# A change to a kernel

A Trainium2 kernel in raw Bass. Each change is traced through the code before it is run; then its result is given, and at the end why.

## The inputs

From the reference program:

~~~python
D_MODEL = 1024
BATCH = 1
SEQ = 512
DEPTH = 1
D_MIX = 2 * D_MODEL
D_POOL = D_MIX // 2
D_MLSTM = D_MIX - D_POOL
POOL_WINDOWS = (2, 4, 8, 16)
N_POOL_GROUPS = len(POOL_WINDOWS)
POOL_GROUP_DIM = D_POOL // N_POOL_GROUPS
N_HEADS = 4
HEAD_DIM = D_MLSTM // N_HEADS
QKV_BLOCK = 4
N_QKV_BLOCKS = D_MLSTM // QKV_BLOCK
CONV_WIDTH = 5
CHUNK = 128
N_DIRS = 2
EPS = 1e-6
NEG_INF = -1e30
DEPTH_2 = 2
N_MIXERS = 2
HEAD_DIM_2 = 64
ROPE_THETA = 10000.0
NORM_EPS = 1e-6
NSA_HEADS = 16
NSA_KV_HEADS = 4
CMP_LEN = 32
CMP_STRIDE = 16
CMP_HIDDEN = 256
SLC_LEN = 64
SLC_TOPK = 16
WIN_LEN = 512
FORCE_BONUS = 1e4
SLC_Q_CHUNK = 16
NSA_IN_DIM = NSA_HEADS * HEAD_DIM_2 + 6 * NSA_KV_HEADS * HEAD_DIM_2 + 3 * NSA_HEADS
SWA_HEADS = 16
SWA_KV_HEADS = 2
SWA_WINDOW = 128
SWA_IN_DIM = SWA_HEADS * HEAD_DIM_2 + 2 * SWA_KV_HEADS * HEAD_DIM_2
Q_BLOCK = 128
D_FF = 2816
CONV_WIDTH_2 = 3
N_A = (DEPTH_2 + 1) // 2
N_B = DEPTH_2 // 2
_drawn_inputs = setup_inputs
def setup_inputs(seed=0):
    out = dict(first_inputs(seed))
    for name, value in second_inputs(seed + 1).items():
        if name != "x":
            out[name + "_2"] = value
    return out
def setup_inputs(seed=0):
    import zlib
    import numpy as np
    out = dict(_drawn_inputs(seed))
    spreads = {}
    factors = {'conv_b': 3.187,
     'nsa_cmp_pe_2': 6.799,
     'nsa_gate_b_2': 3.787,
     'swa_b_qkv_2': 2.982,
     'swa_sinks_2': 59.28,
     'swa_b_o_2': 23.921,
     'ffn_conv_b_2': 3.977,
     'norm_mix_2': 6.056,
     'norm_ffn_2': 2.712,
     'norm_final_2': 7.768}
    for name, (base, spread) in spreads.items():
        noise = np.random.default_rng([zlib.crc32(name.encode()), seed]).standard_normal(out[name].shape)
        drawn = base * np.exp(spread * noise) if base else spread * noise
        out[name] = __import__('jax').numpy.asarray(drawn.astype(out[name].dtype))
    for name, factor in factors.items():
        out[name] = (out[name] * factor).astype(out[name].dtype)
    return out
~~~

## The kernel

This version passes the check below. Parts that the changes do not touch are left out, as marked.

~~~python
from contextlib import ExitStack
import numpy as np
import concourse.bass as bass
from concourse import mybir
F32 = mybir.dt.float32
F32R = mybir.dt.float32r
BF16 = mybir.dt.bfloat16
ALU = mybir.AluOpType
ACT = mybir.ActivationFunctionType
AX = mybir.AxisListType
P = 128
S = 512
NT = S // P
D = 1024
KT = D // P
EPS = 1e-6
# ... lines 17 to 22 left out
HQ = 16
DH = 64
NG = 4
CMP = 31
CP = 32
# ... lines 28 to 35 left out
W0, T0, _w, _t = {}, {}, 0, 0
for _name, _n in STAGES:
    W0[_name], T0[_name] = _w, _t
# ... lines 39 to 43 left out
X0, _x = {}, 0
for _name, _n in XST:
    X0[_name] = _x
    _x += _n
COLS, _c = {}, 0
# ... lines 49 to 52 left out
    COLS[_name] = _c
    _c += _n
NCOL = _c
# ... lines 56 to 59 left out
class Steps:
    def __init__(self, eng, sem):
        self.eng, self.sem, self.n, self.off = eng, sem, 0, 0
    def mark(self, ins):
        ins.then_inc(self.sem, 1)
        self.n += 1
        return self.n
    def wait(self, n=None):
        self.eng.wait_ge(self.sem, self.off + (self.n if n is None else n))
def build(nc, a):
    with ExitStack() as ctx:
        def sb(name, shape, dt=F32):
            return ctx.enter_context(nc.sbuf_tensor("sb_" + name, shape, dt))
        def sem(name):
            return ctx.enter_context(nc.semaphore(name))
        R = sb("resid", [P, KT, S])
        XH = sb("x_hi", [P, KT, S], F32R)
        XL = sb("x_lo", [P, KT, S], F32R)
# ... lines 78 to 80 left out
        cols = sb("cols", [P, NCOL])
        rows = sb("rows", [P, NROW])
        ident = sb("ident", [P, P])
        ones = sb("ones", [P, P])
# ... lines 85 to 87 left out
        rstd = sb("rstd", [P, S])
        small = sb("small", [P, 160])
        PS = ctx.enter_context(nc.psum_tensor("ps", [P, 8, S], F32))
        NA = 30712
        arena = sb("arena", [P, NA])
        def col(name, k=0):
            return cols[:, COLS[name] + k:COLS[name] + k + 1]
        def carve(at, *shape):
            n = int(np.prod(shape))
            v = arena[:, at:at + n]
            if len(shape) == 2:
                v = v.rearrange("p (a b) -> p a b", b=shape[1])
            if len(shape) == 3:
                v = v.rearrange("p (a b c) -> p a b c", b=shape[1], c=shape[2])
            if len(shape) == 4:
                v = v.rearrange("p (a b c d) -> p a b c d", b=shape[1], c=shape[2], d=shape[3])
            return v
# ... lines 105 to 124 left out
        ACOL = carve(o_nm + S, 8, DH)
# ... lines 126 to 132 left out
        SQ, RMS = carve(0, 2, S), carve(1024, S)
# ... lines 134 to 139 left out
        VS, VW = carve(o + 10240, NT, NG, 65), carve(o + 11280, NT, NG, 65)
        VN = 96
        v_rows = [arena[:, o + 10240 + 1040 * m:o + 10240 + 1040 * (m + 1) + VN - 65] for m in range(2)]
        v_pad = arena[:, o + 12320:o + 12352]
        o1 = o + 12352
        CW1 = [carve(o1 + 4096 * i, 16, 2 * P) for i in range(2)]
        OA = carve(o1, NT, 8, 2, DH)
        XB = [carve(o1 + 8192 + 2048 * i, 16, NG, CP) for i in range(2)]
        PE_ = carve(o1 + 8192, 2, 2, S)
        PT_ = carve(o1 + 10240, 2, 2, S)
        o2 = o1 + 12288
        CW2 = carve(o2, 2, 2, P)
        HID = [carve(o2 + 512 + 256 * i, 2, NG, CP) for i in range(2)]
# ... lines 153 to 158 stand in the diff
        PTC = [carve(o1 + 10240 + 512 * i, 4, P) for i in range(2)]
        assert o2 + 4416 <= NA
        MID = carve(o, FT, S)
        AP_ = carve(o + 11264, 2, S + 2)
# ... lines 163 to 166 left out
        nmx = small[:, 4:12].rearrange("p (a b) -> p a b", b=2)
        nmr = small[:, 12:20].rearrange("p (a b) -> p a b", b=2)
        esk = small[:, 20:28].rearrange("p (a b) -> p a b", b=2)
        ske = small[:, 28:36].rearrange("p (a b) -> p a b", b=2)
        rec = small[:, 36:44].rearrange("p (a b) -> p a b", b=2)
# ... lines 172 to 177 stand in the diff
        dn = sb("dn", [P, 4])
        consts_in = sem("consts_in")
        x_in = [sem(f"x_in{k}") for k in range(KT)]
        cols_in = sem("cols_in")
        raw_in = [sem(f"raw_in{i}") for i in range(RAW)]
        zero_set = sem("zero_set")
        hi_made = sem("hi_made")
        tile_split = sem("tile_split")
# ... lines 186 to 192 stand in the diff
        normed = sem("normed")
        down_added = sem("down_added")
        bd_ready = sem("bd_ready")
        pool_in = sem("pool_in")
        conv_ready, c_ready, mz_raw, mz_ready = sem("conv_ready"), sem("c_ready"), sem("mz_raw"), sem("mz_ready")
        pooled_ready, sz_ready, pool_mm, yp_ready = sem("pooled_ready"), sem("sz_ready"), sem("pool_mm"), sem("yp_ready")
        q_mm, q_out, vt_mm, vt_out, gate_mm, g16 = (sem(x) for x in ("q_mm", "q_out", "vt_mm", "vt_out", "gate_mm", "g16"))
        g_placed, f_rest, nm_ready, fm_ready, emt_ready, cols_mm, acol_ready = (
            sem(x) for x in ("g_placed", "f_rest", "nm_ready", "fm_ready", "emt_ready", "cols_mm", "acol_ready"))
        a_ready = sem("a_ready")
        m_bc, s_mm1, wd_ready, w_exp, p_ready, num_mm, num_out = (
            sem(x) for x in ("m_bc", "s_mm1", "wd_ready", "w_exp", "p_ready", "num_mm", "num_out"))
        var_ready, hstd, xhat, yt_mm, skip_ready, ym_ready = (
            sem(x) for x in ("var_ready", "hstd", "xhat", "yt_mm", "skip_ready", "ym_ready"))
        rope_in, kv_ready = sem("rope_in"), sem("kv_ready")
        tok_t, tok_out = sem("tok_t"), sem("tok_out")
        gt_raw, gt_ready = sem("gt_raw"), sem("gt_ready")
        xb_ready, hid_mm, hid_ready, cmp_mm, cmp_ready = (
            sem(x) for x in ("xb_ready", "hid_mm", "hid_ready", "cmp_mm", "cmp_ready"))
        cs_mm, cs_arg, cs_exp, cs_norm, cs_t, cs_tout, cs_o, cs_out = (
            sem(x) for x in ("cs_mm", "cs_arg", "cs_exp", "cs_norm", "cs_t", "cs_tout", "cs_o", "cs_out"))
        s_mm, nmax, p_exp, pt_mm, pt_d, pt_a, o_mm, o_done = (
            sem(x) for x in ("s_mm", "nmax", "p_exp", "pt_mm", "pt_d", "pt_a", "o_mm", "o_done"))
        oa_mm = sem("oa_mm")
        qb_raw, qb_ready = sem("qb_raw"), sem("qb_ready")
        ff_conv, ff_silu, mid_ready, down_mm = sem("ff_conv"), sem("ff_silu"), sem("mid_ready"), sem("down_mm")
        out_ready, out_done = sem("out_ready"), sem("out_done")
        block = ctx.enter_context(nc.Block())
        def psum(bank, n=S):
            return PS[:, bank, 0:n]
# ... lines 223 to 225 left out
        def _(sp):
            for k in range(KT):
                sp.dma_start(R[:, k, :], a["x"][:, k, :]).then_inc(x_in[k], 16)
# ... lines 229 to 240 left out
            for k in range(KT):
                sp.wait_ge(normed, KT + k + 1)
                sp.dma_start(a["out"][:, k, :], R[:, k, :]).then_inc(out_done, 16)
            sp.wait_ge(out_done, 16 * KT)
        @block.gpsimd
        def _(pool):
            def split(it, s, first=False):
                pool.wait_ge(raw_in[s], 16 * (it + 1))
                if not first:
                    pool.wait_ge(tile_used, 4 * it + (s - SPL + 1))
                nc.gpsimd.tensor_tensor(WH[:, s % SPL], raw[:, s], zero.unsqueeze(2).broadcast_to([P, KT, P]), ALU.add
                                        ).then_inc(hi_made, 1)
                pool.wait_ge(hi_made, 4 * it + (s + 1))
                nc.gpsimd.tensor_tensor(WL[:, s % SPL], raw[:, s], WH[:, s % SPL].bitcast(F32),
# ... lines 255 to 261 stand in the diff
                for s in range(RAW):
                    split(it, s)
            for s in range(NW % RAW):
                split(NW // RAW, s)
        @block.scalar
        def _(act):
            step = Steps(act, act_step)
            act.dma_start(cols[:], a["cols"]).then_inc(cols_in, 16)
            def constants():
                for dst, name in ((wqkv, "wqkv"), (bdm, "bdm"), (poolw, "pool_w"),
                                  (invc, "invc"), (wg, "wg"), (ident[:], "ident"), (rows[:], "rows"),
# ... lines 273 to 297 stand in the diff
            for j in range(KT):
                act.wait_ge(freed, 16 + j + 1)
                nc.scalar.activation(SZ[:, j], SZ[:, j], ACT.Silu).then_inc(sz_ready, 1)
            for j in range(KT):
                act.wait_ge(freed, 24 + j + 1)
                nc.scalar.activation(MZ[:, j], MZ[:, j], ACT.Silu).then_inc(mz_ready, 1)
            act.wait_ge(tile_used, W0["wo_pool"])
            for k in range(KT):
                act.wait_ge(yp_ready, k + 1)
                nc.scalar.copy(XH[:, k], SZ[:, k]).then_inc(xh_ready, 1)
            act.wait_ge(xl_ready, X0["wo_pool"] + KT)
# ... lines 309 to 323 left out
            step.wait()
            step.mark(nc.scalar.activation(t[64:128], t[64:128], ACT.Exp, scale=-1.0))
            step.wait()
            nc.scalar.activation(t[64:128], t[64:128], ACT.Ln, bias=1.0).then_inc(f_rest, 1)
            act.wait_ge(fm_ready, 1)
            nc.scalar.activation(gr[5][0:64], gr[4][0:64], ACT.Exp, scale=-1.0).then_inc(emt_ready, 1)
            act.wait_ge(acol_ready, 1)
            for h in range(HEADS):
                act.wait_ge(wd_ready, 2 * (h + 1))
                for j in range(NT):
                    for d in range(2):
# ... lines 335 to 337 left out
                        bias = ACOL[:, j, 32 * d + h:32 * d + h + 1]
# ... lines 339 to 341 left out
                        if others[1] > others[0]:
                            nc.scalar.activation(w[:, rest:rest + others[1] - others[0]],
                                                 PS[:, 6 + d, others[0]:others[1]], ACT.Exp, bias=bias)
                        nc.scalar.activation(w[:, dg:dg + P], WD[:, d, j], ACT.Exp, bias=bias).then_inc(w_exp, 1)
            for j in range(KT):
                nc.scalar.mul(C[:, j], C[:, j], col("skip", j)).then_inc(skip_ready, 1)
            act.wait_ge(var_ready, 1)
            nc.scalar.activation(rv[:], rv[:], ACT.Sqrt).then_inc(hstd, 1)
            act.wait_ge(tile_used, W0["wo_m"])
            for k in range(KT):
                act.wait_ge(ym_ready, k + 1)
                nc.scalar.copy(XH[:, k], MZ[:, k]).then_inc(xh_ready, 1)
# ... lines 354 to 361 stand in the diff
                                     ACT.Gelu_apprx_tanh).then_inc(hid_ready, 1)
            act.wait_ge(gt_raw, 1)
            nc.scalar.activation(GT, GT, ACT.Sigmoid).then_inc(gt_ready, 1)
            def c_exp(i):
# ... lines 366 to 400 left out
            def attention(units, v0, swa):
                def exps(v):
# ... lines 403 to 409 left out
                    nc.scalar.activation(PE_[:, v % 2, 0, 0:n], PS[:, 2 + 2 * (v % 2), 0:n], ACT.Exp,
                                         bias=nmr[:, v % 4, 0:1])
                    nc.scalar.activation(PE_[:, v % 2, 1, 0:n], PS[:, 3 + 2 * (v % 2), 0:n], ACT.Exp,
                                         bias=nmr[:, v % 4, 1:2]).then_inc(p_exp, 1)
# ... lines 414 to 425 left out
            def attention_out(stage, n0):
                act.wait_ge(tile_used, W0[stage])
                for c in range(KT):
                    act.wait_ge(oa_mm, n0 + c + 1)
                    nc.scalar.copy(XH[:, c], psum(2 + c % 2)).then_inc(xh_ready, 1)
            def ffn(layer):
# ... lines 432 to 435 left out
                x0, w0, wd = X0[f"down{layer}"], W0[f"gu{layer}"], W0[f"down{layer}"]
                for f in range(FT):
                    if f < 4:
                        act.wait_ge(tile_used, wd)
                    else:
                        act.wait_ge(tile_used, wd + f - 3)
                    act.wait_ge(mid_ready, layer * FT + f + 1)
# ... lines 443 to 455 stand in the diff
                bias = col("b_k") if j == 0 else col("b_q", j - 1) if j < 9 else col("b_v")
                nc.scalar.activation(b, b, ACT.Identity, bias=bias).then_inc(qb_ready, 1)
            act.wait_ge(tok_t, 6)
# ... lines 459 to 482 stand in the diff
                return (T0[stage] + j) % 2
# ... lines 484 to 490 stand in the diff
                        ins = nc.vector.scalar_tensor_tensor(R[:, k], psum(b), col(bias, k), R[:, k], ALU.add, ALU.add)
# ... lines 492 to 503 stand in the diff
                    BD[n], wqkv[:, n].unsqueeze(2).broadcast_to([P, KT, 32, 4]),
                    bdm.unsqueeze(1).unsqueeze(3).broadcast_to([P, KT, 32, 4]), ALU.mult))
            for dst, src in ((identb[:], ident[:]), (masks[:], masks32), (cmask[:], cmask32)):
# ... lines 507 to 511 left out
            step.wait()
            for j in range(KT):
                b = product("in", j)
                nc.vector.tensor_tensor(U[:, j, UPAD:UPAD + S], psum(b), rstd[:], ALU.mult).then_inc(freed, 1)
                dve.wait_ge(freed, j + 1)
                step.mark(nc.vector.tensor_scalar(C[:, j], U[:, j, 0:S], col("conv_w", j), col("conv_b", j), ALU.mult, ALU.add))
                for t in range(1, TAPS):
                    step.wait()
# ... lines 520 to 525 left out
            for j in range(KT):
# ... lines 527 to 532 left out
                nc.vector.tensor_tensor(x[:, 8:8 + S], psum(b), rstd[:], ALU.mult).then_inc(freed, 1)
                dve.wait_ge(freed, 8 + j + 1)
                src, dst, width, sh = x, s0, 536, 1
                while sh < w:
                    width -= sh
                    step.mark(nc.vector.tensor_tensor(dst[:, 0:width], src[:, 0:width], src[:, sh:sh + width], ALU.add))
                    step.wait()
                    src, dst, sh = dst, (s1 if dst is s0 else s0), 2 * sh
                step.mark(nc.vector.tensor_tensor(dst[:, 0:S], src[:, 8 - left:8 - left + S], invc[:, j // 2], ALU.mult))
                step.wait()
                nc.vector.tensor_tensor(pooled[:, j], dst[:, 0:S], x[:, 8:8 + S], ALU.subtract).then_inc(pooled_ready, 1)
            for j in range(KT):
                b = product("in", 16 + j)
                nc.vector.tensor_tensor(SZ[:, j], psum(b), rstd[:], ALU.mult).then_inc(freed, 1)
            dve.wait_ge(pooled_ready, KT)
            for j in range(KT):
                b = product("in", 24 + j)
                nc.vector.tensor_tensor(MZ[:, j], psum(b), rstd[:], ALU.mult).then_inc(freed, 1)
# ... lines 551 to 567 left out
            step.wait()
            step.mark(nc.vector.tensor_tensor_scan(F[0:32], one5[64:96], lf[64:96], 0.0, ALU.mult, ALU.add))
            step.mark(nc.vector.tensor_tensor_scan(F[32:64, ::-1], one5[96:128, ::-1], lf[96:128, ::-1], 0.0, ALU.mult, ALU.add))
            step.wait()
            nc.vector.tensor_tensor(A[0:64], PS[0:64, 6, :], F[0:64], ALU.subtract).then_inc(a_ready, 1)
# ... lines 573 to 576 left out
            step.wait()
            nc.vector.tensor_scalar(NM[0:64], M[0:64], -1.0, None, ALU.mult).then_inc(nm_ready, 1)
            nc.vector.tensor_tensor(FM[0:64], F[0:64], M[0:64], ALU.add).then_inc(fm_ready, 1)
# ... lines 580 to 584 left out
            def weights(h):
                for d in range(2):
                    dve.wait_ge(m_bc, 2 * h + d + 1)
                    nc.vector.tensor_tensor(WD[:, d], psum(6 + d).rearrange("p (j t) -> p j t", j=NT),
                                            masks[:, d].unsqueeze(1).broadcast_to([P, NT, P]), ALU.add).then_inc(wd_ready, 1)
# ... lines 590 to 600 left out
            def head_out(h):
                for i in range(NT):
                    for d in range(2):
# ... lines 604 to 608 left out
                        step.wait()
                        step.mark(nc.vector.tensor_tensor(dn[:, 1:2], PS[:, b, 256:257], dn[:, 0:1], ALU.max))
                        step.wait()
                        step.mark(nc.vector.reciprocal(dn[:, 2:3], dn[:, 1:2]))
                        step.wait()
# ... lines 614 to 621 left out
                    step.wait()
                    step.mark(nc.vector.bn_aggr(mv[:, 4 * h + i], bn6))
                    step.wait()
# ... lines 625 to 630 left out
            nc.vector.tensor_scalar(rv[:], mv[:, :, 1], EPS, None, ALU.add).then_inc(var_ready, 1)
            dve.wait_ge(hstd, 1)
            step.mark(nc.vector.reciprocal(rv[:], rv[:]))
            step.wait()
            for h in range(HEADS):
                for i in range(NT):
                    hh = H[:, i, HD * h:HD * (h + 1)]
                    nc.vector.tensor_scalar(hh, hh, mv[:, 4 * h + i, 0:1], rv[:, 4 * h + i:4 * h + i + 1],
                                            ALU.subtract, ALU.mult).then_inc(xhat, 1)
            for j in range(KT):
                dve.wait_ge(yt_mm, j + 1)
                dve.wait_ge(skip_ready, j + 1)
                dve.wait_ge(mz_ready, j + 1)
                step.mark(nc.vector.scalar_tensor_tensor(C[:, j], psum(2 + j % 2), col("mh", j), C[:, j], ALU.mult, ALU.add))
                step.wait()
# ... lines 646 to 667 stand in the diff
                if ropes[0]:
                    dve.wait_ge(rope_in, ropes[0])
                ropes[0] += 1
                step.mark(nc.vector.stream_shuffle(TS, src, swap))
                ins = nc.vector.scalar_tensor_tensor(TM, src, scale, c_, ALU.mult, ALU.mult)
# ... lines 673 to 676 left out
                step.wait()
                step.mark(nc.vector.scalar_tensor_tensor(TS, TS, scale, s_, ALU.mult, ALU.mult))
                step.wait()
                if signal is not None:
                    dve.wait_ge(signal, first)
                nc.vector.tensor_tensor(out, TM, TS, ALU.add).then_inc(rope_in, 1)
            def compression_input(kv, src):
                pe0 = COLS["pe_k" if kv == 0 else "pe_v"]
                for g in range(NG):
# ... lines 686 to 688 left out
                    for par in range(2):
                        for mh in range(2):
                            ins = nc.vector.tensor_tensor(
                                XB[kv][DH * par:DH * par + DH, 8 * mh:8 * mh + 8, g, 0:CMP],
                                tok[:, par, :, mh:mh + CMP],
                                pe[:, par, 8 * mh:8 * mh + 8].unsqueeze(2).broadcast_to([DH, 8, CMP]), ALU.add)
                            ins.then_inc(xb_ready, 1)
            t0 = T0["nsa"]
            for j, out in ((0, KC[:, 0]), (1, KC[:, 1])):
                rotary(psum(product("nsa", j)), csr, snr, out, 1.0, freed, t0 + j + 1)
            for j in range(2):
                nc.vector.tensor_tensor(VC[:, j], psum(product("nsa", 2 + j)), rstd[:], ALU.mult).then_inc(freed, 1)
            for n, out in enumerate((KS[:, 0], KS[:, 1], KW[:, 0], KW[:, 1])):
                rotary(psum(product("nsa", 4 + n)), csr, snr, out, 1.0, freed, t0 + 5 + n)
            dve.wait_ge(rope_in, 6)
# ... lines 704 to 712 stand in the diff
                if j >= 2:
                    dve.wait_ge(tok_t, j - 1)
                nc.vector.tensor_tensor((TS, TM)[j % 2], psum(b), rstd[:], ALU.mult).then_inc(freed, 1)
            def c_arg(i):
# ... lines 717 to 720 left out
                step.wait()
# ... lines 722 to 724 left out
                step.wait()
                step.mark(nc.vector.tensor_scalar(cst[:, 0], cst[:, 0], 1e20, None, ALU.min))
                step.wait()
# ... lines 728 to 737 left out
            def c_norm(i):
                dve.wait_ge(cs_exp, i + 1)
                step.mark(nc.vector.tensor_reduce(cst[:, 1], SX[i % 2], AX.X, ALU.add))
                step.wait()
                step.mark(nc.vector.tensor_scalar(cst[:, 1], cst[:, 1], 1e-30, None, ALU.max))
                step.wait()
                step.mark(nc.vector.reciprocal(cst[:, 2], cst[:, 1]))
                step.wait()
# ... lines 746 to 748 left out
                step.wait()
# ... lines 750 to 769 left out
            nc.vector.tensor_tensor(GT, psum(7).rearrange("p (t x) -> p t x", x=P)[:, :, 0:48],
                                    rows[:, 0:48].unsqueeze(1).broadcast_to([P, NT, 48]), ALU.add).then_inc(gt_raw, 1)
# ... lines 772 to 783 left out
            def attention(units, v0, swa):
                def maxima(v):
# ... lines 786 to 794 left out
                    step.wait()
# ... lines 796 to 798 left out
                    nc.vector.tensor_tensor(ske[:, v % 4], nmr[:, v % 4], nsk.rearrange("p (a b) -> p a b", a=2)[:, :, c],
                                            ALU.subtract).then_inc(qb_raw, 1)
# ... lines 801 to 807 left out
                def output(v):
# ... lines 809 to 811 left out
                    if swa:
                        dve.wait_ge(p_exp, v + 1)
                        step.mark(nc.vector.tensor_tensor(rec[:, 2], o_[:, :, DH], esk[:, v % 4], ALU.add))
                        step.wait()
# ... lines 816 to 818 left out
                    step.wait()
                    w = rec[:, 0]
                    if not swa:
                        g = GT[:, i].rearrange("p (g x) -> p g x", x=12)[:, 2 * (c // 4):2 * (c // 4) + 2, 3 * (c % 4) + 1 + m]
                        step.mark(nc.vector.tensor_tensor(rec[:, 1], rec[:, 0], g, ALU.mult))
                        step.wait()
# ... lines 825 to 846 left out
            def attention_out(stage, n0):
                for c in range(KT):
                    dve.wait_ge(oa_mm, n0 + c + 1)
                    lo(stage, c, psum(2 + c % 2))
            def ffn(layer):
# ... lines 852 to 855 left out
                step.wait()
                before = step.n
                with dve.Fori(0, FT // 2) as it:
                    step.off = 4 * it
                    for b in range(2):
                        w = [fcw[:, bass.ds(t * FT + b + 2 * it, 1)] for t in range(3)]
                        bias = fcb[:, bass.ds(b + 2 * it, 1)]
                        bank = (t0 + 2 * b) % 2
                        dve.wait_ge(tile_used, W0[st] + 4 * it + (2 * b + 1))
                        nc.vector.tensor_tensor(AP_[:, b, 2:2 + S], psum(bank), rstd[:], ALU.mult).then_inc(freed, 1)
                        dve.wait_ge(freed, t0 + 4 * it + (2 * b + 1))
                        step.mark(nc.vector.tensor_scalar(CV[:, b], AP_[:, b, 0:S], w[0], bias, ALU.mult, ALU.add))
                        step.wait()
                        step.mark(nc.vector.scalar_tensor_tensor(CV[:, b], AP_[:, b, 1:1 + S], w[1], CV[:, b], ALU.mult, ALU.add))
                        step.wait()
                        nc.vector.scalar_tensor_tensor(CV[:, b], AP_[:, b, 2:2 + S], w[2], CV[:, b], ALU.mult, ALU.add
                                                       ).then_inc(ff_conv, 1)
                        dve.wait_ge(tile_used, W0[st] + 4 * it + (2 * b + 2))
                        nc.vector.tensor_tensor(TU[:, b], psum(1 - bank), rstd[:], ALU.mult).then_inc(freed, 1)
                        dve.wait_ge(freed, t0 + 4 * it + (2 * b + 2))
# ... lines 876 to 879 left out
                for f in range(FT):
                    dve.wait_ge(xh_ready, X0[f"down{layer}"] + f + 1)
                    nc.vector.tensor_tensor(XL[:, f % 4], MID[:, f], XH[:, f % 4].bitcast(F32), ALU.subtract).then_inc(xl_ready, 1)
                for k in range(KT):
                    if k < KT - 1:
                        dve.wait_ge(down_mm, (KT - 1) * layer + k + 1)
                    else:
                        dve.wait_ge(tile_used, W0[f"down{layer}"] + FT)
# ... lines 888 to 897 stand in the diff
            t0 = T0["swa"]
            for j in range(10):
                b = product("swa", j)
                if j >= 2:
                    dve.wait_ge(rope_in, 14 + j - 1)
                nc.vector.tensor_tensor(TB[:, j % 2], psum(b), rstd[:], ALU.mult).then_inc(freed, 1)
                if j >= 1:
                    dve.wait_ge(qb_ready, j)
                    rotary(TB[:, (j - 1) % 2], cs, sn, KS[:, 0] if j == 1 else QN[:, j - 2],
# ... lines 907 to 926 stand in the diff
            def channel_major(stage, j, n, xname=None):
                w, t = W0[stage] + j, T0[stage] + j
                x = X0[xname or stage]
                wait_bank(t)
                pe.wait_ge(tile_split, w + 1)
                s = w % SPL
                for k in range(KT):
                    if j == 0:
                        pe.wait_ge(xh_ready, x + k + 1)
                        pe.wait_ge(xl_ready, x + k + 1)
                    out = psum(t % 2)
                    mm(out, WH[:, s, k], XH[:, k], start=(k == 0), stop=False)
                    mm(out, WH[:, s, k], XL[:, k], start=False, stop=False)
                    ins = mm(out, WL[:, s, k], XH[:, k], start=False, stop=(k == KT - 1))
                ins.then_inc(tile_used, 1)
            def linear(stage, n=KT, q=None):
# ... lines 943 to 949 stand in the diff
                    pe.wait_ge(tok_out, bank_free - 1)
                for i in range(NT):
                    ins = nc.tensor.transpose(PS[:, 7, P * i:P * (i + 1)], src[:, P * i:P * (i + 1)], ident[:])
                ins.then_inc(tok_t, 1)
            def head_scores(h):
                for j in range(NT):
                    if h >= 1:
                        pe.wait_ge(p_ready, 8 * (h - 1) + 2 * j + 2)
                    for e in range(2):
                        ins = mm(psum(2 + j), K1[:, 2 * h + e, P * j:P * (j + 1)], Q1[:, 2 * h + e], start=(e == 0), stop=(e == 1))
# ... lines 960 to 972 left out
            for j in range(KT + 1):
                if j < KT:
                    pe.wait_ge(c_ready, j + 1)
                    for n, src in enumerate((C[:, j], C[:, j], U[:, j, UPAD:UPAD + S])):
                        if j >= 1:
                            pe.wait_ge(q_out, 3 * (j - 1) + n + 1)
                        mm(psum(2 + n), BD[n][:, j].rearrange("p a b -> p (a b)"), src, start=True, stop=True).then_inc(q_mm, 1)
# ... lines 980 to 992 left out
            mm(psum(6), place_w[0:16], G16[0:16], start=True, stop=True).then_inc(g_placed, 1)
# ... lines 994 to 1031 left out
            for h in range(HEADS):
# ... lines 1033 to 1039 left out
                pe.wait_ge(freed, T0["wo_pool"] + POOL_TILES[h][-1] + 1)
                numerators(h)
            pe.wait_ge(xhat, 16)
            for j in range(KT):
                if j >= 2:
                    pe.wait_ge(ym_ready, j - 1)
                for i in range(NT):
# ... lines 1047 to 1053 stand in the diff
            for kv in range(2):
                for ht in range(2):
                    for m in range(16):
                        ins = mm(PS[:, 2 + kv, P * ht:P * (ht + 1)], CW1[kv][:, m, P * ht:P * (ht + 1)],
                                 XB[kv][:, m].rearrange("p g c -> p (g c)"), start=(m == 0), stop=(m == 15))
                ins.then_inc(hid_mm, 1)
            channel_major("nsa", 16, 21)
            pe.wait_ge(hid_ready, 2)
            for ht in range(2):
                ins = mm(PS[:, 4, 0:P], CW2[:, 0, ht], HID[0][:, ht].rearrange("p g c -> p (g c)"), start=(ht == 0), stop=(ht == 1))
# ... lines 1064 to 1125 left out
            pe.wait_ge(freed, T0["nsa_o"])
# ... lines 1127 to 1178 left out
            def attention_out(stage, n0, units):
                pe.wait_ge(o_done, units)
                for c in range(KT):
                    if c >= 2:
                        pe.wait_ge(xl_ready, X0[stage] + c - 1)
# ... lines 1184 to 1270 left out
def _layout(i):
# ... lines 1272 to 1279 left out
    kv = lambda n: nw[:, HQ * DH + 256 * n:HQ * DH + 256 * (n + 1)]
# ... lines 1281 to 1283 left out
    nsa = np.concatenate([kv(0)[:, k4], kv(1), kv(2)[:, k4], kv(4)[:, k4], nw[:, :HQ * DH][:, rot(head_nsa)],
                          gates, kv(3), kv(5)], 1)
    sw, sbias = f["swa_w_qkv_2"][0], f["swa_b_qkv_2"][0]
    swa = np.concatenate([sw[:, HQ * DH:HQ * DH + P][:, k2], sw[:, :HQ * DH][:, rot(head_swa)], sw[:, HQ * DH + P:]], 1)
# ... lines 1288 to 1338 left out
~~~

## The check

Each version is built for the chip and then run in the instruction-level simulator with its race detector on. The run must end, and the outputs must be finite and agree with the reference within bounds. A version can fail by a data race, a semaphore race, a deadlock, NaN or inf, wrong values, a read of memory that it has not written, or a refusal by the build. The simulator fills memory that was never written with NaN and refuses most reads of bytes that still belong to an earlier tile.

## Change 1, to the kernel above

~~~diff
--- before.py
+++ after.py
@@ -153,6 +153,7 @@
         HIDR = carve(o2 + 1024, NG, 2, 2 * CP)
         BDK = carve(o2 + 1536, 2, P)
         BDV = carve(o2 + 1792, 2, 4, DH)
+        RS1 = carve(o2 + 2304, S)
         TS, TM = carve(o2 + 3200, S), carve(o2 + 3712, S)
         GT = carve(o2 + 4224, NT, 48)
         SX = [carve(o1 + 8192 + 512 * i, HQ, CP) for i in range(2)]
@@ -172,6 +173,7 @@
         nsk = small[:, 44:60]
         cst = small[:, 60:108].rearrange("p (a b) -> p a b", b=16)
         bn6 = small[:, 108:114]
+        eps = small[:, 120:121]
         zero = sb("zero", [P, KT])[:, :]
         mv = sb("mv", [P, 16, 2])
         rv = sb("rv", [P, 16])
@@ -186,7 +188,8 @@
         tile_used = sem("tile_used")
         freed = sem("freed")
         xh_ready, xl_ready = sem("xh_ready"), sem("xl_ready")
-        sq_ready, sq_sum, rms_ready, std_ready = sem("sq_ready"), sem("sq_sum"), sem("rms_ready"), sem("std_ready")
+        sq_ready, sq_acc, sq_sum, std_ready = sem("sq_ready"), sem("sq_acc"), sem("sq_sum"), sem("std_ready")
+        gains_ready, ms_ready = sem("gains_ready"), sem("ms_ready")
         rstd_ready = sem("rstd_ready")
         dve_step = sem("dve_step")
         act_step = sem("act_step")
@@ -255,7 +258,8 @@
                                         ALU.subtract).then_inc(tile_split, 1)
             nc.gpsimd.memset(zero, 0.0).then_inc(zero_set, 1)
             nc.gpsimd.memset(ones[:], 1.0).then_inc(zero_set, 1)
-            pool.wait_ge(zero_set, 2)
+            nc.gpsimd.memset(eps, EPS).then_inc(zero_set, 1)
+            pool.wait_ge(zero_set, 3)
             for s in range(RAW):
                 split(0, s, first=s < SPL)
             with pool.Fori(1, NW // RAW) as it:
@@ -273,25 +277,30 @@
                                   (masks32, "masks"), (cmask32, "cmask"),
                                   (place_w[0:16], "place")):
                     act.dma_start(dst, a[name]).then_inc(consts_in, 16)
-            def norm(q, ready, gain=None, x=None, used=0, late=False):
-                if gain:
-                    if used:
-                        act.wait_ge(tile_used, used)
-                    for k in range(KT):
-                        act.wait_ge(*ready(k))
-                        nc.scalar.mul(XH[:, k], R[:, k], col(gain, k)).then_inc(xh_ready, 1)
-                if late:
-                    constants()
+            def square(q, k, ready=None):
+                if ready:
+                    act.wait_ge(*ready(k))
+                if k == 0 and q:
+                    act.wait_ge(rstd_ready, q)
+                if k >= 3:
+                    act.wait_ge(sq_acc, 7 * q + k - 2)
+                nc.scalar.activation(SQ[:, k % 2] if k else RMS, R[:, k], ACT.Square).then_inc(sq_ready, 1)
+            def times_gain(ready, gain, used=0):
+                if used:
+                    act.wait_ge(tile_used, used)
                 for k in range(KT):
-                    if not gain:
-                        act.wait_ge(*ready(k))
-                    if 8 * q + k >= 2:
-                        act.wait_ge(sq_sum, 8 * q + k - 1)
-                    nc.scalar.activation(SQ[:, k % 2], R[:, k], ACT.Square).then_inc(sq_ready, 1)
-                act.wait_ge(rms_ready, q + 1)
-                nc.scalar.activation(RMS, RMS, ACT.Sqrt).then_inc(std_ready, 1)
+                    act.wait_ge(*ready(k))
+                    nc.scalar.mul(XH[:, k], R[:, k], col(gain, k)).then_inc(xh_ready, 1)
+            def root(q):
+                act.wait_ge(sq_sum, q + 1)
+                nc.scalar.activation(RMS, psum(7), ACT.Sqrt, scale=1.0 / D, bias=eps).then_inc(std_ready, 1)
             act.wait_ge(cols_in, 16)
-            norm(0, lambda k: (x_in[k], 16), "g_in", late=True)
+            times_gain(lambda k: (x_in[k], 16), "g_in")
+            constants()
+            for k in range(KT):
+                square(0, k)
+            act.wait_ge(zero_set, 3)
+            root(0)
             for j in range(KT):
                 act.wait_ge(conv_ready, j + 1)
                 nc.scalar.activation(C[:, j], C[:, j], ACT.Silu).then_inc(c_ready, 1)
@@ -354,8 +363,22 @@
             act.wait_ge(xl_ready, X0["wo_m"] + KT)
             for dst, name in ((cs, "cos"), (sn, "sin"), (CW1[0], "cmp_w1k"), (CW1[1], "cmp_w1v"), (CW2, "cmp_w2")):
                 act.dma_start(dst, a[name]).then_inc(consts_in, 16)
-            norm(1, lambda k: (freed, T0["wo_m"] + k + 1))
-            norm(2, lambda k: (normed, k + 1), "g_mix0", used=W0["nsa"])
+            act.wait_ge(rstd_ready, 1)
+            act.wait_ge(gains_ready, 1)
+            def two_squares(k):
+                act.wait_ge(freed, T0["wo_m"] + k + 1)
+                if k >= 2:
+                    act.wait_ge(sq_acc, 7 + 2 * (k - 1))
+                nc.scalar.activation(SQ[:, 0] if k else RMS, R[:, k], ACT.Square).then_inc(sq_ready, 1)
+                nc.scalar.activation(SQ[:, 1] if k else rstd[:], R[:, k], ACT.Square, scale=col("g_out", k)
+                                     ).then_inc(sq_ready, 1)
+            for k in range(KT - 1):
+                two_squares(k)
+            times_gain(lambda k: (freed, T0["wo_m"] + k + 1), "g_mix0", W0["nsa"])
+            two_squares(KT - 1)
+            root(1)
+            act.wait_ge(ms_ready, 1)
+            nc.scalar.activation(RMS, RMS, ACT.Sqrt, scale=1.0 / D, bias=eps).then_inc(std_ready, 1)
             for kv in range(2):
                 act.wait_ge(hid_mm, kv + 1)
                 nc.scalar.activation(HID[kv], PS[:, 2 + kv, 0:2 * P].rearrange("p (a b c) -> p a b c", a=2, b=NG),
@@ -443,13 +466,21 @@
                     nc.scalar.copy(XH[:, f % 4], MID[:, f]).then_inc(xh_ready, 1)
             attention(NSA_UNITS, 0, False)
             attention_out("nsa_o", 0)
-            norm(3, lambda k: (freed, T0["nsa_o"] + k + 1), "g_ffn0", used=W0["gu0"])
+            done = lambda k: (freed, T0["nsa_o"] + k + 1)
+            for k in range(KT - 1):
+                square(3, k, done)
+            times_gain(done, "g_ffn0", W0["gu0"])
+            square(3, KT - 1)
+            root(3)
             ffn(0)
             act.wait_ge(mid_ready, FT)
             act.wait_ge(tile_used, W0["swa"])
             for dst, name in ((cs, "cos"), (sn, "sin")):
                 act.dma_start(dst, a[name]).then_inc(consts_in, 16)
-            norm(4, lambda k: (down_added, k + 1), "g_mix1", used=W0["swa"])
+            times_gain(lambda k: (down_added, k + 1), "g_mix1", W0["swa"])
+            for k in range(KT):
+                square(4, k)
+            root(4)
             for j in range(10):
                 act.wait_ge(freed, T0["swa"] + j + 1)
                 b = TB[:, j % 2]
@@ -459,24 +490,37 @@
             nc.scalar.copy(VS[:, :, 0:2, 0:DH], psum(7).rearrange("p (t g d) -> p t g d", t=NT, d=DH)).then_inc(tok_out, 1)
             attention(SWA_UNITS, len(NSA_UNITS), True)
             attention_out("swa_o", KT)
-            norm(5, lambda k: (freed, T0["swa_o"] + k + 1), "g_ffn1", used=W0["gu1"])
+            done = lambda k: (freed, T0["swa_o"] + k + 1)
+            for k in range(KT - 1):
+                square(5, k, done)
+            times_gain(done, "g_ffn1", W0["gu1"])
+            square(5, KT - 1)
+            root(5)
             ffn(1)
-            norm(6, lambda k: (down_added, KT + k + 1))
+            for k in range(KT):
+                square(6, k, lambda k: (down_added, KT + k + 1))
+            root(6)
         @block.vector
         def _(dve):
             step = Steps(dve, dve_step)
-            def norm(q, x=None, gain=None):
-                if gain:
-                    for k in range(KT):
-                        dve.wait_ge(xh_ready, X0[x] + k + 1)
-                        nc.vector.scalar_tensor_tensor(XL[:, k], R[:, k], col(gain, k), XH[:, k].bitcast(F32),
-                                                       ALU.mult, ALU.subtract).then_inc(xl_ready, 1)
-                if q == 2:
-                    dve.wait_ge(normed, KT)
-                dve.wait_ge(sq_sum, 8 * (q + 1))
-                nc.vector.tensor_scalar(RMS, psum(7), 1.0 / D, EPS, ALU.mult, ALU.add).then_inc(rms_ready, 1)
+            def split_rest(x, gain):
+                for k in range(KT):
+                    dve.wait_ge(xh_ready, X0[x] + k + 1)
+                    nc.vector.scalar_tensor_tensor(XL[:, k], R[:, k], col(gain, k), XH[:, k].bitcast(F32),
+                                                   ALU.mult, ALU.subtract).then_inc(xl_ready, 1)
+            def add_square(q, k):
+                dve.wait_ge(sq_ready, 8 * q + k + 1)
+                if 7 * q + k > 1:
+                    dve.wait_ge(sq_acc, 7 * q + k - 1)
+                nc.vector.tensor_tensor(RMS, RMS, SQ[:, k % 2], ALU.add).then_inc(sq_acc, 1)
+            def add_two_squares(k):
+                for n, total in enumerate((RMS, rstd[:])):
+                    dve.wait_ge(sq_ready, 8 + 2 * k + n + 1)
+                    dve.wait_ge(sq_acc, 7 + max(2 * (k - 2) + n + 1, 0))
+                    nc.vector.tensor_tensor(total, total, SQ[:, n], ALU.add).then_inc(sq_acc, 1)
+            def inverse(q, out):
                 dve.wait_ge(std_ready, q + 1)
-                nc.vector.reciprocal(rstd[:], RMS).then_inc(rstd_ready, 1)
+                nc.vector.reciprocal(out, RMS).then_inc(rstd_ready, 1)
                 dve.wait_ge(rstd_ready, q + 1)
             def product(stage, j):
                 dve.wait_ge(tile_used, W0[stage] + j + 1)
@@ -484,7 +528,7 @@
             def lo(stage, k, src):
                 dve.wait_ge(xh_ready, X0[stage] + k + 1)
                 nc.vector.tensor_tensor(XL[:, k], src, XH[:, k].bitcast(F32), ALU.subtract).then_inc(xl_ready, 1)
-            def add_residual(stage, bias=None, tiles=range(KT)):
+            def add_residual(stage, bias=None, tiles=range(KT), behind=None):
                 for k in tiles:
                     b = product(stage, k)
                     if bias:
@@ -492,12 +536,17 @@
                     else:
                         ins = nc.vector.tensor_tensor(R[:, k], psum(b), R[:, k], ALU.add)
                     ins.then_inc(freed, 1)
-            def norm_in_place(gain, n0):
-                for k in range(KT):
-                    nc.vector.scalar_tensor_tensor(R[:, k], R[:, k], col(gain, k), rstd[:], ALU.mult, ALU.mult
-                                                   ).then_inc(normed, 1)
+                    if behind and k >= 1:
+                        behind(k - 1)
+            def norm_tile(k, gain, by):
+                nc.vector.scalar_tensor_tensor(R[:, k], R[:, k], col(gain, k), by, ALU.mult, ALU.mult).then_inc(normed, 1)
             dve.wait_ge(cols_in, 16)
-            norm(0, "in", "g_in")
+            split_rest("in", "g_in")
+            for k in range(1, KT):
+                add_square(0, k)
+            g2 = cols[:, COLS["g_mix0"]:COLS["g_mix0"] + KT]
+            nc.vector.tensor_tensor(g2, g2, cols[:, COLS["g_out"]:COLS["g_out"] + KT], ALU.mult).then_inc(gains_ready, 1)
+            inverse(0, rstd[:])
             dve.wait_ge(consts_in, 16 * 10)
             for n in range(3):
                 step.mark(nc.vector.tensor_tensor(
@@ -646,22 +695,35 @@
                 nc.vector.tensor_tensor(MZ[:, j], C[:, j], MZ[:, j], ALU.mult).then_inc(ym_ready, 1)
             for k in range(KT):
                 lo("wo_m", k, MZ[:, k])
-            add_residual("wo_m")
-            norm(1)
-            norm_in_place("g_out", 0)
-            norm(2, "nsa", "g_mix0")
+            def behind_wo_m(k):
+                if k >= 1:
+                    add_two_squares(k)
+                if k == 1:
+                    for kv in range(2):
+                        step.mark(nc.vector.memset(XB[kv], 0.0))
+                if k == 2:
+                    step.mark(nc.vector.memset(BDV, 0.0))
+                    step.mark(nc.vector.memset(VS[:, :, :, DH:DH + 1], 1.0))
+                    step.mark(nc.vector.memset(VW[:, :, :, DH:DH + 1], 1.0))
+                    step.mark(nc.vector.memset(v_pad, 0.0))
+                    step.mark(nc.vector.memset(BDK, 0.0))
+            add_residual("wo_m", behind=behind_wo_m)
+            dve.wait_ge(gains_ready, 1)
+            split_rest("nsa", "g_mix0")
+            add_two_squares(KT - 1)
+            inverse(1, RS1)
+            step.mark(nc.vector.tensor_tensor(RMS, psum(6), RS1, ALU.mult))
+            step.wait()
+            nc.vector.tensor_tensor(RMS, RMS, RS1, ALU.mult).then_inc(ms_ready, 1)
+            inverse(2, rstd[:])
+            step.mark(nc.vector.tensor_tensor(rstd[:], rstd[:], RS1, ALU.mult))
+            step.wait()
             dve.wait_ge(consts_in, 16 * 15)
             rotary_tables = [(csr, cs), (snr, sn)]
             for dst, src in rotary_tables:
                 step.mark(nc.vector.tensor_tensor(dst, src, rstd[:], ALU.mult))
-            for kv in range(2):
-                step.mark(nc.vector.memset(XB[kv], 0.0))
-            step.mark(nc.vector.memset(BDV, 0.0))
-            step.mark(nc.vector.memset(VS[:, :, :, DH:DH + 1], 1.0))
-            step.mark(nc.vector.memset(VW[:, :, :, DH:DH + 1], 1.0))
-            step.mark(nc.vector.memset(v_pad, 0.0))
-            step.mark(nc.vector.memset(BDK, 0.0))
             step.wait()
+            dve.wait_ge(xl_ready, X0["nsa"] + KT)
             swap = [p ^ 16 for p in range(32)]
             ropes = [0]
             def rotary(src, c_, s_, out, scale, signal, first=None):
@@ -704,9 +766,11 @@
             dve.wait_ge(freed, t0 + 4)
             compression_input(0, KC)
             for n in range(4):
+                norm_tile(n, "g_out", RS1)
                 rotary(psum(product("nsa", 8 + n)), csr, snr, QN[:, n], float(DH) ** -0.5, freed, t0 + 9 + n)
             compression_input(1, VC)
             for n in range(4, 8):
+                norm_tile(n, "g_out", RS1)
                 rotary(psum(product("nsa", 8 + n)), csr, snr, QN[:, n], float(DH) ** -0.5, freed, t0 + 9 + n)
             def tokens(j):
                 b = product("nsa", 16 + j)
@@ -888,10 +952,16 @@
                     nc.vector.tensor_tensor(R[:, k], psum(k), R[:, k], ALU.add).then_inc(down_added, 1)
             attention(NSA_UNITS, 0, False)
             attention_out("nsa_o", 0)
-            add_residual("nsa_o")
-            norm(3, "gu0", "g_ffn0")
+            dve.wait_ge(normed, KT)
+            add_residual("nsa_o", behind=lambda k: k and add_square(3, k))
+            split_rest("gu0", "g_ffn0")
+            add_square(3, KT - 1)
+            inverse(3, rstd[:])
             ffn(0)
-            norm(4, "swa", "g_mix1")
+            split_rest("swa", "g_mix1")
+            for k in range(1, KT):
+                add_square(4, k)
+            inverse(4, rstd[:])
             step.mark(nc.vector.tensor_scalar(nsk, rows[:, 48:64], -1.0, None, ALU.mult))
             step.mark(nc.vector.memset(VS[:, :, :, DH:DH + 1], 1.0))
             dve.wait_ge(consts_in, 16 * 17)
@@ -907,20 +977,28 @@
                            1.0 if j == 1 else float(DH) ** -0.5, None)
             attention(SWA_UNITS, len(NSA_UNITS), True)
             attention_out("swa_o", KT)
-            add_residual("swa_o", "b_o")
-            norm(5, "gu1", "g_ffn1")
+            add_residual("swa_o", "b_o", behind=lambda k: k and add_square(5, k))
+            split_rest("gu1", "g_ffn1")
+            add_square(5, KT - 1)
+            inverse(5, rstd[:])
             ffn(1)
-            norm(6)
-            norm_in_place("g_fin", KT)
+            for k in range(1, KT):
+                add_square(6, k)
+            inverse(6, rstd[:])
+            for k in range(KT):
+                norm_tile(k, "g_fin", rstd[:])
         @block.tensor
         def _(pe):
             mm = nc.tensor.matmul
             def norm(q):
-                for k in range(KT):
-                    pe.wait_ge(sq_ready, 8 * q + k + 1)
-                    if k == 0 and q == 0:
-                        pe.wait_ge(zero_set, 2)
-                    mm(psum(7), ones[:], SQ[:, k % 2], start=(k == 0), stop=(k == KT - 1)).then_inc(sq_sum, 1)
+                pe.wait_ge(sq_acc, 7 * (q + 1))
+                if q == 0:
+                    pe.wait_ge(zero_set, 2)
+                mm(psum(7), ones[:], RMS, start=True, stop=True).then_inc(sq_sum, 1)
+            def two_norms():
+                pe.wait_ge(sq_acc, 7 * 3)
+                mm(psum(7), ones[:], RMS, start=True, stop=True).then_inc(sq_sum, 1)
+                mm(psum(6), ones[:], rstd[:], start=True, stop=True).then_inc(sq_sum, 1)
             def wait_bank(t):
                 if t >= 2:
                     pe.wait_ge(freed, t - 1)
@@ -943,7 +1021,7 @@
                 for j in range(n):
                     channel_major(stage, j, n)
                     if j == 0 and q is not None:
-                        norm(q)
+                        two_norms() if q == 2 else norm(q)
             def turn_values(n, src, ready, value, bank_free):
                 pe.wait_ge(ready, value)
                 if bank_free:
@@ -1047,7 +1125,6 @@
                     ins = nc.tensor.transpose(PS[:, 2 + j % 2, P * i:P * (i + 1)], H[:, i, P * j:P * (j + 1)], ident[:])
                 ins.then_inc(yt_mm, 1)
             linear("wo_m")
-            norm(1)
             linear("nsa", 16, 2)
             pe.wait_ge(xb_ready, 32)
             pe.wait_ge(consts_in, 16 * 15)
~~~

### Trace

**Step 1. The diff, hunk by hunk.**
- `RS1 = carve(o2 + 2304, S)` takes arena columns o2+2304 to o2+2816.
- `eps = small[:, 120:121]` is one new column.
- Semaphores: `rms_ready` goes; `sq_acc`, `gains_ready`, `ms_ready` come.
- Pool: a third memset (`eps`), and `pool.wait_ge(zero_set, 3)`.
- ACT: `norm` becomes `square`, `times_gain`, `root`; the first square goes to `RMS`, the root reads `psum(7)`.
- ACT after wo_m: `two_squares` fills `RMS` and `rstd`, then `root(1)` and a second square root.
- ACT norms 3 to 6: the squares run per tile.
- DVE: `add_square`, `add_two_squares`, `inverse(q, out)`, `norm_tile`, `behind`.
- DVE: g_mix0 is multiplied by g_out in `cols`; memsets move behind the wo_m residual; `RS1` scaling is added; `norm_tile` sits among the rotaries.
- PE: `norm` is one matmul; `two_norms` writes banks 7 and 6; `norm(1)` after wo_m goes.

**Step 2. The constant column.** `eps` is written by Pool, and `act.wait_ge(zero_set, 3)` stands before `root(0)`. Three increments exist, so all three memsets are in. As a [P,1] bias it is a legal pointer operand. PE waits for `zero_set` 2 before reading `ones`. That threshold was the total before and is now two of three, all from Pool; `ones` is second in queue order. A later memset overtaking it is only a weak suspicion and is not the deciding matter.

**Step 3. Norm 0 counts.** ACT: k=0 writes `RMS`, k=1 `SQ[1]`, k=2 `SQ[0]`; k=3 waits `sq_acc >= 1`, the add of k=1, before rewriting `SQ[1]`; k=7 waits 5, the add of k=5. DVE: add k=1 waits `sq_ready >= 2`; k=2 waits `sq_ready >= 3` and `sq_acc >= 1`; k=7 waits `sq_ready >= 8` and `sq_acc >= 6`. The total is 7. PE waits 7 and raises `sq_sum` to 1; `root(0)` waits 1 and overwrites `RMS` after PE has read it. `inverse(0)` waits `std_ready >= 1`. The loop is sound.

**Step 4. The merged gain.** DVE multiplies `g2` in place after `split_rest("in", ...)`, which uses another column range. ACT waits `gains_ready >= 1` before the g_mix0 multiply, and DVE waits the same before `split_rest("nsa", ...)`. Both readers are covered.

**Step 5. The two accumulations.** Does ACT overwrite `rstd` while it is still needed? The first write waits `freed >= T0["wo_m"] + 1`. The printed `rstd` readers of the "in" stage each raise `freed` themselves, so that count contains them.

`sq_ready` stands at 8 after norm 0. `two_squares(k)` brings it to 8+2k+1 and 8+2k+2, matching `8 + 2 * k + n + 1`. For k=1 DVE waits 11 and 12 and `sq_acc >= 7`. For k=2 it waits 13 and 14 and `sq_acc` 8 and 9, the previous add into each total. For k=7 it waits 23 and 24 and `sq_acc` 18 and 19. ACT at k=2 waits `sq_acc >= 9`, both adds of k=1; at k=7 it waits 19, both adds of k=6. The end is 21.

Does it hang? Add 6 runs behind residual tile 7, before `split_rest`. ACT's `two_squares(6)` needs `freed` for tile 6 and the adds of k=5, both earlier. `times_gain` then feeds `split_rest`; `two_squares(7)` needs only the adds of k=6. No cycle appears.

**Step 6. `two_norms`.** PE waits `sq_acc >= 21`, then issues

`mm(psum(7), ones[:], RMS, ...).then_inc(sq_sum, 1)`, bringing `sq_sum` from 1 to 2, and

`mm(psum(6), ones[:], rstd[:], ...).then_inc(sq_sum, 1)`, bringing it from 2 to 3.

ACT's `root(1)` waits `sq_sum >= 2`, so for the first product alone. It writes `RMS` and raises `std_ready` to 2. The `RMS` overwrite is ordered after PE's read by that same wait.

**Step 7. Who waits for the second product?** DVE runs `inverse(1, RS1)`: `std_ready >= 2`, reciprocal, `rstd_ready >= 2`. Next comes `nc.vector.tensor_tensor(RMS, psum(6), RS1, ALU.mult)`. The question is which line orders that read after the write of bank 6.

The chain backwards is DVE, `std_ready` 2, ACT, `sq_sum` 2, the first matmul. The second matmul lies after the first on PE. The Trainium skill's TensorE page says matmuls start and complete in program order, so completion of the first says nothing of the second. The earlier DVE waits (`xh_ready`, `sq_ready`, `sq_acc`, `gains_ready`) are all met without the second matmul. No DVE line waits on `sq_sum`, and the printed DVE block from `split_rest` to that read is whole. Nothing closes the question.

**Step 8. Does a later line repair it?** ACT's next wait is `ms_ready >= 1`, raised by DVE after the read. The first wait that needs `sq_sum` 3 is `root(3)`, with 4, far later. `inverse(2, rstd[:])` also writes `rstd`, the second matmul's moving operand, equally without a wait on that matmul. So there is a read after write on bank 6 and a write after read on `rstd`, both unordered. The PSUM page warns that a TensorE write and a VectorE access to one bank and quadrant at once are a collision. Timing may separate them, since a square root and a reciprocal lie between, but the detector looks for an order and there is none.

**Step 9. Remaining places.** `norm_tile` rewrites `R` after the wait `xl_ready >= X0["nsa"] + KT`, and ACT's last reads of `R` precede `std_ready` 2. The algebra holds: XH carries R·g_out·g_mix, and `rstd` becomes RS1/sqrt(RS1²·mean((R·g_out)²)+EPS).

Norms 3 to 6: `square(3, 0)` waits `rstd_ready >= 3`; `sq_ready` starts from 24 = 8·3, `sq_acc` from 21 = 7·3, `sq_sum` from 3. The wait `normed >= KT` before `add_residual("nsa_o")` covers all eight tiles. `RS1` starts where `BDV` ends (1792+512=2304) and ends before `TS` at 3200; other uses of that range are in left-out lines.

**Step 10. Weighing.** The counts, the algebra and the order of the blocks hold. One access does not: DVE's read of `psum(6)` rests on `std_ready` 2, which rests on `sq_sum` 2, while the producing matmul raises it to 3. The gap is there on every schedule. A hang is not expected, and wrong values would appear only if the timing were unlucky. The forecast is a data race reported on PSUM bank 6, with `rstd` as its companion.

Verdict before the run: it fails with a data race (chance of passing: 7 in 100).

### Result

The version failed with a data race.

~~~text
PsumBankConflict: PSUM bank conflict (core 0): DVE READ(ps) and the earlier PE WRITE(ps) both use PSUM bank 6, partitions 0-31, and nothing orders them: the earlier instruction is PE instruction #1436 and engine DVE is only synchronized with PE instructions through #1435.
Prior Instruction I-6839 :  PE Matmult out=[dt.float32@ps_set+3072:[[4096, 128], [1, 512]]] in=[dt.float32@sb_rstd_set:[[512, 128], [1, 512]], dt.float32@sb_ones_set:[[128, 128], [1, 128]]] start_tensor_calc=True stop_tensor_calc=True tile_size=(128, 128) tile_position=(0, 0)  update:S[sq_sum]++1
Current Instruction I-2701 : DVE TensorTensor wait:S[rstd_ready]>=2 out=[dt.float32@sb_arena_set+1024:[[30712, 128], [1, 512]]] in=[dt.float32@ps_set+3072:[[4096, 128], [1, 512]], dt.float32@sb_arena_set+28480:[[30712, 128], [1, 512]]] op=AluOpType.mult  update:S[dve_step]++1
~~~

## Trying a fix

Step 7 found it: I-6839, PE's #1436, is the second matmul, and DVE is synchronized only through #1435, the first, before I-2701 reads bank 6. A DVE wait for `sq_sum` 3 at that read orders it and also Step 8's `rstd` overwrite.

~~~diff
--- before.py
+++ after.py
@@ -713,4 +713,5 @@
             add_two_squares(KT - 1)
             inverse(1, RS1)
+            dve.wait_ge(sq_sum, 3)
             step.mark(nc.vector.tensor_tensor(RMS, psum(6), RS1, ALU.mult))
             step.wait()
~~~

Norm 0 raises `sq_sum` to 1 and `two_norms` to 3, so the wait contains the second matmul. PE needs only `sq_acc` 21 and earlier tiles for it, so no cycle arises. The next increment follows `sq_acc` 28, which DVE raises later, so the count cannot race. The remaining risk is a second fault in left-out lines, such as another use of the columns of `RS1` or of bank 6; it is moderate. Chance of passing: 82 in 100.

The patched version passed the check.

The run confirms the patch under the check, which reports nothing further; the patched version was not run on a chip. The added wait cures the fault and gives up only the unordered overlap: it stands after `inverse(1, RS1)`, so the first square root and reciprocal still need not wait for the second product. Making `root(1)` wait for 3 would also order the read, but hold that square root too.

## Why change 1 failed

A wait orders only the increments that its count contains and what is ordered before them; the rule comes from the message and the code. Before the change, `dve.wait_ge(sq_sum, 8 * (q + 1))` stood directly before DVE's `psum(7)` read and counted all eight products.

A chip is exposed too: the PSUM page's collision can return wrong data as well as an error. The square root and reciprocal would likely separate the accesses in time (not run).

The trace in hindsight. Steps 6 and 7 decided it, and both hold. Recounted: 7 + 14 = 21 for `sq_acc`, 8 + 16 = 24 for `sq_ready`, and the thresholds 18 and 19 at k=7; all agree.

Step 8's second hazard, the rewrite of `rstd`, is not named by the message; the patched version orders it with the same wait. Step 2's wait for `zero_set` 2 of 3 remains in the patched version and was not reported. Pool raises `tile_split` only behind its own wait for 3, and in `linear` the first `channel_major` waits for `tile_split` before `norm`; the call with `q` 0 is in left-out lines. Step 9 left other uses of the `RS1` range to left-out lines; the pass shows no conflict there under the check.

To carry over. When two matmuls with different readers raise the same semaphore, trace each reader's wait to a count that contains the matmul it actually reads: a chain through another engine that waits for the first count says nothing of the second bank, nor of the second matmul's operand.
